# A change to a kernel

A Trainium2 kernel in Tile. Each change is traced through the code before it is run; then its result is given, and at the end why.

## The inputs

From the reference program:

~~~python
D_MODEL = 1024
BATCH = 1
SEQ = 1024
DEPTH = 1
GRID_W = 64
CTX_LEN = 256
EPS = 1e-6
SSD_HEADS = 16
SSD_HEAD_DIM = 64
SSD_INNER = SSD_HEADS * SSD_HEAD_DIM
SSD_GROUPS = 2
SSD_HPG = SSD_HEADS // SSD_GROUPS
SSD_STATE = 128
SSD_CONV = 3
SSD_CHUNK = 128
BC_WIDTH = SSD_GROUPS * SSD_STATE
XBC_WIDTH = SSD_INNER + 2 * BC_WIDTH
DA_HEADS = 4
DA_QK_DIM = 64
DA_V_DIM = 2 * DA_QK_DIM
DA_INNER = DA_HEADS * DA_V_DIM
Q_BLOCK = 128
ROPE_BASE = 10000.0
ROPE_AXIS_DIM = DA_QK_DIM // 2
MIX_WIDTH = SSD_INNER + DA_INNER
SPLITS = (SSD_INNER,
          SSD_INNER + XBC_WIDTH,
          SSD_INNER + XBC_WIDTH + 2 * SSD_HEADS,
          SSD_INNER + XBC_WIDTH + 2 * SSD_HEADS + DA_INNER,
          SSD_INNER + XBC_WIDTH + 2 * SSD_HEADS + 2 * DA_INNER)
IN_WIDTH = SPLITS[-1] + DA_INNER
D_FF = 2816
FFN_CONV = 3
kernel_name = 'hybrid_ssd_diffattn_dit_block'
F32 = jnp.float32
_first_inputs = setup_inputs
~~~

The reference program's inputs, by name, type and shape:

~~~text
x: float32 [1, 1024, 1024]
c: float32 [1, 1024]
ctx: float32 [1, 256, 1024]
c_ctx: float32 [1024]
w_mod: float32 [1, 1024, 6144]
b_mod: float32 [1, 6144]
norm1_g: float32 [1, 1024]
w_in: float32 [1, 1024, 4128]
conv_w: float32 [1, 3, 1536]
conv_b: float32 [1, 1536]
a_log: float32 [1, 2, 16]
dt_bias: float32 [1, 2, 16]
d_skip: float32 [1, 2, 16]
ssd_norm_g: float32 [1, 1024]
lam_q1: float32 [1, 64]
lam_k1: float32 [1, 64]
lam_q2: float32 [1, 64]
lam_k2: float32 [1, 64]
subln_g: float32 [1, 128]
w_out: float32 [1, 1536, 1024]
norm2_g: float32 [1, 1024]
w_up: float32 [1, 1024, 5632]
ffn_conv_w: float32 [1, 3, 2816]
ffn_conv_b: float32 [1, 2816]
w_down: float32 [1, 2816, 1024]
final_g: float32 [1024]
~~~

## The kernel

This version passes the check below. Parts that the changes do not touch are left out, as marked.

~~~python
import math
from contextlib import ExitStack
import numpy as np
import concourse.bass as bass
import concourse.tile as tile
from concourse import mybir
F32 = mybir.dt.float32
F32R = mybir.dt.float32r
AF = mybir.ActivationFunctionType
ALU = mybir.AluOpType
AX = mybir.AxisListType
PSUM = bass.MemoryType.PSUM
DRAM = bass.MemoryType.DRAM
P = 128
D = 1024
KT = D // P
SEQ = 1024
CTX = 256
TOK = SEQ + CTX
NT = TOK // P
CT = CTX // P
NL = SEQ // P
NH = 16
HD = 64
INNER = 1024
NG = 2
NS = 128
DA_H = 4
QK = 64
VD = 128
FF = 2816
NJ = FF // P
EPS = 1e-6
LAM_INIT = 0.8 - 0.6 * math.exp(-0.3 * 0)
GRID_W = 64
A_FILL = 0.9
# ... lines 37 to 44 stand in the diff
G_BUFS = 3
HB_BUFS = 2
Z_BUFS = 2
T_BUFS = 2
S_COST = 3.4
M_COST = 1.2
G_LONG = 3.3
G_A = 1.1
G_B = 2.3
N_EARLY = 2
E_B22 = "gvgv"
E_S1 = "vvvv"
E_T1 = "vvvv"
E_S3 = "vvvv"
E_S2 = "vvvv"
E_T2 = "vvvv"
E_T3 = "vvvv"
E_S4 = "gvgg"
# ... lines 63 to 71 left out
def r32(ap):
    return ap.bitcast(F32)
class Prog:
    def __init__(self, tc, io, dbg=None):
        self.tc, self.nc, self.io, self.dbg = tc, tc.nc, io, dbg or {}
        self.pin = False
    def pool(self, es, name, bufs=1, side="left", space=None):
        kw = dict(name=name, bufs=bufs, reuse_waits="tile")
        if space is not None:
            kw["space"] = space
        if space is None:
            kw["side"] = side
        if space is DRAM:
            kw.pop("reuse_waits")
        return es.enter_context(self.tc.tile_pool(**kw))
    def stat_pool(self, es, name, bufs):
        p = self.pool(es, name, bufs, space=PSUM)
        return lambda n: p.tile([P, 512], F32, tag="st", name=n)
    def split(self, hi, lo, src, lo_eng=None):
        nc = self.nc
        nc.scalar.copy(hi, src)
        (lo_eng or nc.vector).tensor_tensor(out=lo, in0=src, in1=hi, op=ALU.subtract)
    def load_w(self, src, kt=KT, w=P, gain=None):
        nc, wp = self.nc, self.wp
        raw = wp.tile([P, kt, w], F32, tag="raw", bufs=self.w_raw, name="w_raw")
        hi = wp.tile([P, kt, w], F32R, tag="hi", bufs=self.w_split, name="w_hi")
        lo = wp.tile([P, kt, w], F32R, tag="lo", bufs=self.w_split, name="w_lo")
        nc.sync.dma_start(raw, src)
        if gain is not None:
            nc.gpsimd.tensor_tensor(out=raw, in0=raw, in1=gain.unsqueeze(2).broadcast_to([P, kt, w]), op=ALU.mult)
        self.split(hi, lo, raw, nc.gpsimd)
        return hi, lo
    def pe(self, ins):
        if self.pin:
            self.tc.keep_in_program_order(ins)
        return ins
    def mm(self, out, lhsT, rhs, start=True, stop=True):
        self.pe(self.nc.tensor.matmul(out, lhsT=lhsT, rhs=rhs, start=start, stop=stop))
    def mm3(self, out, lhs, rhs, first, last):
        self.mm(out, lhs[0], rhs[0], first, False)
        self.mm(out, lhs[1], rhs[0], False, False)
        self.mm(out, lhs[0], rhs[1], False, last)
    def dense(self, out, w, xhi, xlo, t0, n):
        kt = w[0].shape[1]
        for k in range(kt):
            self.mm3(out, (w[0][:, k, :], w[1][:, k, :]),
                     (xhi[:, k, t0:t0 + n], xlo[:, k, t0:t0 + n]), k == 0, k == kt - 1)
    def col_sums(self, sp, pp, src):
        *_, part = self.col_sum_steps(sp, pp, src, len(src))
        return part
    def col_sum_steps(self, sp, pp, src, n):
        nc = self.nc
        for i, s in enumerate(src):
# ... lines 125 to 127 left out
            yield
            if i == 0:
                ps = pp("cs_ps")
            j = i % 4
            self.pe(nc.tensor.matmul(ps[32 * j:32 * j + 32, :m], lhsT=self.ones[:, :32], rhs=sq[:, :m], start=i < 4,
                                     stop=i >= n - 4, tile_position=(0, 32 * j)))
        part = sp.tile([P, 512], F32, name="part", bufs=1)
        nc.scalar.copy(part[:, :m], ps[:, :m])
        yield part[:, :m]
    def col_rstd(self, sp, pp, part, n_feat, s0=None):
        nc = self.nc
        nb = part.shape[-1] // P
        ps = pp("cr_ps")
        rhs = self.inv32[:, 0:2] if s0 is None else self.gsel
        w = 2 if s0 is None else 4
        for b in range(nb):
            self.mm(ps[:, b * w:b * w + w], part[:, b * P:(b + 1) * P], rhs)
        rs = sp.tile([P, 4, w], F32, name="rcol", bufs=2)
        rs = rs[:, :nb, :]
        ms = ps[:, :nb * w].rearrange("p (b w) -> p b w", w=w)
        if s0 is None:
            nc.scalar.activation(rs, ms, AF.Sqrt, bias=self.eps[:, 0:1], scale=1.0 / n_feat)
        else:
            nc.vector.tensor_tensor(out=rs, in0=s0, in1=s0, op=ALU.mult)
            nc.vector.tensor_scalar_mul(rs, rs, n_feat * EPS)
            nc.vector.tensor_tensor(out=rs, in0=ms, in1=rs, op=ALU.add)
            nc.scalar.activation(rs, rs, AF.Sqrt, scale=1.0 / n_feat)
        nc.vector.reciprocal(out=rs, in_=rs)
        return rs
    def bcast_cols(self, sp, pp, rs, h):
        nc = self.nc
        dg = sp.tile([P, 4, P], F32, name="dg", bufs=self.dg_bufs)
        nb = rs.shape[1]
        for b in range(nb):
            nc.vector.tensor_scalar_mul(dg[:, b, :], self.ident, rs[:, b, h:h + 1])
        ps = pp("bc_ps")
        ps = ps[:, :nb * P]
        self.mm(ps, self.ones, dg[:, :nb, :].rearrange("p b t -> p (b t)"))
        return ps
    def rstd_steps(self, sp, pp, src, n, n_feat, out=None):
        for part in self.col_sum_steps(sp, pp, src, n):
            yield
        rs = self.col_rstd(sp, pp, part, n_feat)
        yield
        bc = self.bcast_cols(sp, pp, rs, 0)
        if out is None:
            out = sp.tile([P, 512], F32, name="rs", bufs=2)
        out = out[:, :bc.shape[-1]]
        self.nc.scalar.copy(out, bc)
        yield out
    def token_rstd(self, sp, pp, src, n_feat):
        *_, out = self.rstd_steps(sp, pp, src, len(src), n_feat)
        return out
    def build(self):
        with ExitStack() as es:
# ... lines 183 to 191 stand in the diff
            self.pin, self.rest = True, False
            at = self.attention(att)
            z = self.zproj(hw)
            self.run(at, z, A_FILL, False)
            hw.close()
            sd = self.ssd(ssd)
            self.run(at, sd, B_FILL, True)
            self.pin = False
            att.close()
            e_pa.close()
            def ssd_rest():
                self.rest = True
                for _ in sd:
                    pass
                ssd.close()
            with ExitStack() as e:
                self.mixffn(e, ssd_rest, e_pm)
    def run(self, at, filler, fill, drain):
        debt = 0.0
        for tile_no, gap in at:
            debt += fill * gap
            while debt > 0:
                cost = next(filler, None)
                if cost is None:
# ... lines 216 to 219 left out
    def consts(self, es):
        nc, io = self.nc, self.io
        cp = self.cp = self.pool(es, "cp")
        self.dp = self.pool(es, "dp", space=DRAM)
        self.w_raw, self.w_split = 2, 3
        self.sq_bufs = self.dg_bufs = 2
        def ld(name, shape, src=None, eng=None):
            t = cp.tile(shape, F32, name="c_" + name)
            (eng or nc.gpsimd).dma_start(t, io[name] if src is None else src)
            return t
        self.cc = cp.tile([P, KT, 2], F32, name="cc")
        nc.scalar.dma_start(self.cc[:, :, 0], io["c_col"])
        nc.scalar.dma_start(self.cc[:, :, 1], io["cctx_col"])
        self.masks = ld("masks", [P, 3, P], eng=nc.scalar)
        self.ident, self.tri_f, self.tri_b = (self.masks[:, i, :] for i in range(3))
# ... lines 235 to 237 left out
        nc.vector.tensor_reduce(out=self.gsel, in_=self.ident.rearrange("p (g r) -> p g r", r=32), axis=AX.X, op=ALU.add)
# ... lines 239 to 243 left out
        self.bmod = ld("bmod", [P, 48])
        self.g1 = ld("g1", [P, KT])
# ... lines 246 to 253 left out
        bc = lambda n: io[n].broadcast_to([P, 32])
        self.alog = ld("alog", [P, 32], bc("alog"))
        self.dtb = ld("dtb", [P, 32], bc("dtb"))
        self.dsk = ld("dskp", [P, 2, NH], io["dskp"].broadcast_to([P, 2, NH]))
        lamv = self.lamv = cp.tile([P, 4, QK], F32, name="lamv")
        for i, n in enumerate(("lq1", "lk1", "lq2", "lk2")):
            nc.gpsimd.dma_start(lamv[:, i, :], io[n].broadcast_to([P, QK]))
        self.sc = cp.tile([P, KT, 2], F32, name="sc")
        nc.scalar.activation(self.sc, self.cc, AF.Silu)
        self.s0 = cp.tile([P, NL, DA_H], F32, name="s0")
        self.modc = cp.tile([P, 2, 16], F32, name="modc")
        self.modl = cp.tile([P, 32], F32, name="modl")
        self.amod = cp.tile([P, 2, KT], F32, name="amod")
        self.vd = self.dp.tile([DA_H, 2, P, NT, VD], F32R, name="vd")
        self.qd = self.dp.tile([2, 4, 2, 2, 32, SEQ], F32R, name="qd")
        self.kd = self.dp.tile([2, 4, 2, 2, 32, TOK], F32R, name="kd")
        self.xtok = self.dp.tile([NT, P, INNER], F32, name="xtok")
        self.btok = self.dp.tile([NT, P, NG * NS], F32, name="btok")
        self.bt = self.dp.tile([NG, P, SEQ], F32, name="bt")
        self.ct = self.dp.tile([NG, P, SEQ], F32, name="ct")
        self.zt = self.dp.tile([KT, P, SEQ], F32, name="zt")
        self.gd = self.dp.tile([NL, NG, P, 8, P], F32, name="gd")
        self.hbd = self.dp.tile([NT, P, INNER], F32, name="hbd")
        self.yd = self.dp.tile([KT, P, SEQ], F32, name="yd")
        self.od = self.dp.tile([DA_H, P, SEQ], F32, name="od")
        self.x1d = self.dp.tile([KT, P, SEQ], F32, name="x1d")
        self.gf_d = self.dp.tile([NJ, P, SEQ], F32, name="gf_d")
        self.atd = self.dp.tile([2, P, P], F32, name="atd")
    def consts_late(self):
        nc, cp = self.nc, self.cp
        for t in (self.convw, self.convb, self.gs):
            nc.vector.tensor_scalar_mul(t, t, 0.5)
        self.aneg = cp.tile([P, 32], F32, name="aneg")
        nc.scalar.activation(self.aneg, self.alog, AF.Exp)
        nc.vector.tensor_scalar_mul(self.aneg, self.aneg, -1.0)
        self.dsum = self.dsk[:, 0, :]
        nc.vector.tensor_add(self.dsum, self.dsum, self.dsk[:, 1, :])
        self.subg8 = cp.tile([P, 1], F32, name="subg8")
        nc.vector.tensor_scalar_mul(self.subg8, self.subg, 1.0 - LAM_INIT)
        lj = cp.tile([P, 2, QK], F32, name="lj")
        ls = cp.tile([P, 2], F32, name="ls")
        for i in range(2):
            nc.vector.tensor_tensor(out=lj[:, i, :], in0=self.lamv[:, 2 * i, :], in1=self.lamv[:, 2 * i + 1, :], op=ALU.mult)
        nc.vector.tensor_reduce(out=ls, in_=lj, axis=AX.X, op=ALU.add)
        nc.scalar.activation(ls, ls, AF.Exp)
        self.nlam = cp.tile([P, 1], F32, name="nlam")
        nc.vector.tensor_sub(self.nlam, ls[:, 1:2], ls[:, 0:1])
        nc.vector.tensor_scalar_add(self.nlam, self.nlam, -LAM_INIT)
    def startup(self, es):
        nc, io = self.nc, self.io
        self.hlp = self.pool(es, "hl", side="right")
        hl = self.hl = [self.hlp.tile([P, KT, SEQ], F32R, name=f"hl{i}") for i in range(2)]
        self.hc_es = ExitStack()
# ... lines 307 to 383 stand in the diff
        raw = self.vwp.tile([P, KT, 272], F32, name="vraw", bufs=1)
        w = [self.vwp.tile([P, KT, 272], F32R, name=f"vw{i}", bufs=2) for i in range(2)]
        nc.sync.dma_start(raw, self.io["wV"][half])
        self.split(w[0], w[1], raw, nc.gpsimd)
        self.vws.append(w)
        return w
# ... lines 390 to 396 stand in the diff
    def decay_prep(self, gp, c, g):
        nc = self.nc
        i, r0 = c + CT, c * NH + g * 8
        R = gp.tile([P, 2, 8, P], F32, name="R", bufs=2)
        for d in range(2):
            nc.sync.dma_start(R[:, d], self.atd[d][r0:r0 + 8].unsqueeze(0).broadcast_to([P, 8, P]))
            a_s = self.acum[:, d, i, g * 8:g * 8 + 8].unsqueeze(2).broadcast_to([P, 8, P])
            nc.gpsimd.tensor_tensor(out=R[:, d], in0=R[:, d], in1=a_s, op=ALU.add)
        nc.vector.tensor_tensor(out=R[:, 0], in0=R[:, 0], in1=R[:, 1], op=ALU.max)
        nc.scalar.activation(R[:, 0], R[:, 0], AF.Exp, scale=-1.0)
        for o, d, tri in ((1, 0, self.tri_f), (0, 1, self.tri_b)):
            for h in range(8):
                dt = self.dtt[:, d, i, g * 8 + h:g * 8 + h + 1]
                nc.vector.scalar_tensor_tensor(out=R[:, o, h, :], in0=R[:, 0, h, :], scalar=dt, in1=tri,
# ... lines 411 to 423 stand in the diff
                if ctx:
                    pc = pp.tile([P, 512], F32, tag="sm", name="pc")
                    self.dense(pc[:, :CTX], w, *hc, 0, CTX)
                for t in range(2):
                    self.dense(pl[:, t * 512:(t + 1) * 512], w, *hl, t * 512, 512)
# ... lines 429 to 461 stand in the diff
            prep = iter([(c, g) for c in range(NL) for g in range(NG)])
            gp = self.pool(e, "gpp")
            with ExitStack() as e2:
                rp = self.pool(e2, "rp", 2)
                cs = rp.tile([P, 2, SEQ], F32, bufs=1, name="cs")
                nc.sync.dma_start(cs, io["rope"])
                for pair in range(2):
                    for u0, ctx, dst in ((U_K, True, self.kd), (U_Q, False, self.qd)):
                        (ca, la), (cb, lb) = unit(u0 + 2 * pair, ctx), unit(u0 + 2 * pair + 1, ctx)
                        def put(ab, r, t0, n):
                            hi = rp.tile([P, 512], F32R, name="rhi", bufs=3)
                            lo = rp.tile([P, 512], F32R, name="rlo", bufs=3)
                            if ctx:
                                self.split(hi[:, :n], lo[:, :n], r)
                            else:
                                nc.scalar.mul(hi[:, :n], r, QK ** -0.5)
                                nc.vector.scalar_tensor_tensor(out=lo[:, :n], in0=r, scalar=QK ** -0.5, in1=hi[:, :n],
                                                               op0=ALU.mult, op1=ALU.subtract)
                            for s, t in ((0, hi), (1, lo)):
                                nc.sync.dma_start(r32(dst[pair, :, s, ab, :, t0:t0 + n]), r32(t[:, :n]))
                        if ctx:
                            put(0, ca[:, :CTX], 0, CTX)
                            put(1, cb[:, :CTX], 0, CTX)
                        base = CTX if ctx else 0
                        for t in range(2):
                            sl = slice(t * 512, (t + 1) * 512)
                            cos, sin = cs[:, 0, sl], cs[:, 1, sl]
                            tm = [rp.tile([P, 512], F32, name=f"tm{i}") for i in range(4)]
                            for o, a, c in ((0, la, cos), (1, lb, sin), (2, lb, cos), (3, la, sin)):
                                nc.vector.tensor_tensor(out=tm[o], in0=a[:, sl], in1=c, op=ALU.mult)
                            nc.gpsimd.tensor_tensor(out=tm[0], in0=tm[0], in1=tm[1], op=ALU.subtract)
                            nc.gpsimd.tensor_tensor(out=tm[2], in0=tm[2], in1=tm[3], op=ALU.add)
                            put(0, tm[0], base + t * 512, 512)
                            put(1, tm[2], base + t * 512, 512)
                        if pair == 0 and ctx:
                            self.dt_prep(pp)
                        else:
                            for _ in range(4):
                                self.decay_prep(gp, *next(prep))
            for a in prep:
                self.decay_prep(gp, *a)
            with ExitStack() as e2:
                cvp = self.pool(e2, "cv", 2)
                def to_tok(u, y):
                    st = cvp.tile([P, NT, P], F32, name="st")
                    for i0 in range(0, NT, 4):
                        n = min(4, NT - i0)
                        pt = pp.tile([P, 4, P], F32, tag="tr", name="ptr")
                        for i in range(n):
                            nc.tensor.transpose(pt[:, i, :], y[:, (i0 + i) * P:(i0 + i + 1) * P], self.ident)
                        nc.any.tensor_copy(out=st[:, i0:i0 + n, :], in_=pt[:, :n, :])
# ... lines 513 to 516 left out
                    nc.sync.dma_start(dst.rearrange("t p f -> p t f"), st)
                prev = None
                for u in range(12):
                    ctx = u < U_C
                    pc, pl = unit(u, ctx)
                    if prev:
                        to_tok(*prev)
                    y = cvp.tile([P, TOK], F32, bufs=4, name="y")
                    prev = (u, y) if ctx else None
                    for ps, o, n in ((pc, 0, CTX), (pl, CTX, SEQ)):
                        if ps is None:
                            continue
                        ys = y[:, o:o + n]
                        nc.scalar.activation(ys, ps[:, :n], AF.Identity, bias=self.convb[:, u:u + 1],
                                             scale=self.convw[:, 1, u:u + 1])
                        nc.vector.scalar_tensor_tensor(out=ys[:, 1:], in0=ps[:, 0:n - 1], scalar=self.convw[:, 0, u:u + 1],
                                                       in1=ys[:, 1:], op0=ALU.mult, op1=ALU.add)
                        nc.vector.scalar_tensor_tensor(out=ys[:, :n - 1], in0=ps[:, 1:n], scalar=self.convw[:, 2, u:u + 1],
                                                       in1=ys[:, :n - 1], op0=ALU.mult, op1=ALU.add)
                        th = cvp.tile([P, SEQ], F32, name="th")
                        nc.scalar.activation(th[:, :n], ys, AF.Tanh)
                        nc.vector.scalar_tensor_tensor(out=ys, in0=th[:, :n], scalar=1.0, in1=ys, op0=ALU.add, op1=ALU.mult)
# ... lines 539 to 544 stand in the diff
        self.ea = self.acum
        nc.scalar.activation(self.ea, self.acum, AF.Exp)
        nc.vector.tensor_add(self.modl, self.modl, self.bmod[:, 16:48])
        self.gate2, self.shift3, self.gate5 = self.modl[:, 0:8], self.modl[:, 8:16], self.modl[:, 24:32]
        self.a2 = cp.tile([P, KT], F32, name="a2")
        nc.vector.scalar_tensor_tensor(out=self.a2, in0=self.modl[:, 16:24], scalar=1.0, in1=self.g2,
                                       op0=ALU.add, op1=ALU.mult)
    def dt_prep(self, pp):
        nc, cp = self.nc, self.cp
        dt = self.dtt
        SH = [P, 2, NT, NH]
        bias = self.dtb.rearrange("p (d h) -> p d h", d=2).unsqueeze(2).broadcast_to(SH)
        an = self.aneg.rearrange("p (d h) -> p d h", d=2).unsqueeze(2).broadcast_to(SH)
        with ExitStack() as e:
            tp = self.pool(e, "dtp")
            t = [tp.tile(SH, F32, name=f"dt{i}") for i in range(4)]
            v = nc.vector
            v.tensor_tensor(out=dt, in0=dt, in1=bias, op=ALU.add)
# ... lines 563 to 567 left out
            v.tensor_tensor(out=t[1], in0=t[0], in1=t[1], op=ALU.mult)
            v.tensor_tensor(out=t[2], in0=t[1], in1=t[1], op=ALU.mult)
            v.tensor_scalar_mul(t[3], t[2], 1.0 / 17)
            for c in (15, 13, 11, 9, 7, 5, 3):
                v.scalar_tensor_tensor(out=t[3], in0=t[3], scalar=1.0 / c, in1=t[2], op0=ALU.add, op1=ALU.mult)
            v.scalar_tensor_tensor(out=t[3], in0=t[3], scalar=1.0, in1=t[1], op0=ALU.add, op1=ALU.mult)
            v.tensor_scalar_max(dt, dt, 0.0)
            v.scalar_tensor_tensor(out=dt, in0=t[3], scalar=2.0, in1=dt, op0=ALU.mult, op1=ALU.add)
            self.acum = cp.tile(SH, F32, name="acum")
            da, acum, atot = t[0], self.acum, t[2]
            v.tensor_tensor(out=da, in0=dt, in1=an, op=ALU.mult)
            self.dte = cp.tile(SH, F32, name="dte")
            self.cd = cp.tile(SH, F32, name="cd")
            for d, tri in ((0, self.tri_f), (1, self.tri_b)):
                for lhs, o in ((tri, acum), (self.ones, atot)):
                    ps = pp.tile([P, 512], F32, tag="tr", name="psd")
                    nc.tensor.matmul(ps[:, :160], lhsT=lhs, rhs=da[:, d].rearrange("p t h -> p (t h)"), start=True, stop=True)
                    v.tensor_copy(o[:, d].rearrange("p t h -> p (t h)"), ps[:, :160])
                ps = pp.tile([P, 512], F32, tag="tr", name="psa")
                nc.tensor.matmul(ps[:, :P], lhsT=da[:, d, CT:, :].rearrange("p t h -> p (t h)"), rhs=tri, start=True, stop=True)
# ... lines 588 to 592 left out
            v.tensor_tensor(out=self.dte, in0=self.dte, in1=dt, op=ALU.mult)
            nc.scalar.activation(self.cd, atot, AF.Exp)
    def zproj(self, es):
        nc = self.nc
        zp = self.pool(es, "zp", 2, side="right")
        for u in range(KT):
            w = self.load_w(self.io["wU"][U_Z + u])
            for t in range(2):
                p = self.pm.tile([P, 512], F32, tag="mm", name="pz")
                sl = slice(t * 512, (t + 1) * 512)
                for k in range(KT):
                    self.mm3(p, (w[0][:, k, :], w[1][:, k, :]), (self.hl[0][:, k, sl], self.hl[1][:, k, sl]),
                             k == 0, k == KT - 1)
                    if k < KT - 1:
                        yield 0.65
                zo = zp.tile([P, 512], F32, name="zo")
                nc.scalar.activation(zo, p, AF.Tanh, scale=0.5)
                nc.vector.scalar_tensor_tensor(out=zo, in0=zo, scalar=1.0, in1=p, op0=ALU.add, op1=ALU.mult)
                nc.sync.dma_start(self.zt[u][:, sl], zo)
                yield 0.65
    def attention(self, es):
        nc = self.nc
        ap = self.pool(es, "ap", 2)
        heads = {}
        def load_head(h):
            pair, hh = divmod(h, 2)
            S, K = [], []
            for c in range(2):
                hc = 2 * hh + c
                s = ap.tile([P, SEQ], F32R, name="S")
                nc.sync.dma_start(r32(s), r32(self.qd[pair, hc].rearrange("a b r t -> (a b r) t")))
                k2 = []
                for part in range(2):
                    kt = ap.tile([P, TOK], F32R, name=f"K{part}")
                    for dup in range(2):
                        nc.sync.dma_start(r32(kt[dup * 64:(dup + 1) * 64, :]),
                                          r32(self.kd[pair, hc, part].rearrange("b r t -> (b r) t")))
                    k2.append(kt)
                S.append(s), K.append(k2)
            v = []
            for s in range(1 if h >= F32_FROM else 2):
                vt = ap.tile([P, NT, VD], F32R, name=f"V{s}")
                nc.sync.dma_start(r32(vt), r32(self.vd[h, s]))
                v.append(vt)
            return S, K, v
        def scores(n, c, st):
            h, qt = divmod(n, NL)
            S, K, _ = heads[h]
            sc = self.pa.tile([P, TOK], F32, tag="sc", name="sc", bufs=1)
            for o, w in ((0, 512), (512, 512), (1024, 256)):
                for i in range(2):
                    self.mm(sc[:, o:o + w], S[c][:, qt * P:(qt + 1) * P], K[c][i][:, o:o + w], i == 0, i == 1)
            et = ap.tile([P, TOK], F32, name="et", bufs=3)
            acc = self.s0[:, qt, h:h + 1] if c == 0 else st[:, 4:5]
            nc.vector.tensor_reduce(out=st[:, c:c + 1], in_=sc, axis=AX.X, op=ALU.max, negate=True)
            nc.scalar.activation(et, sc, AF.Exp, bias=st[:, c:c + 1], accum_out=acc)
            return et
        def weigh(n, st, ex):
            h, qt = divmod(n, NL)
            nc.vector.reciprocal(out=st[:, 5:6], in_=st[:, 4:5])
            nc.vector.scalar_tensor_tensor(out=st[:, 6:7], in0=st[:, 5:6], scalar=self.nlam[:, 0:1],
                                           in1=self.s0[:, qt, h:h + 1], op0=ALU.mult, op1=ALU.mult)
            nc.vector.scalar_tensor_tensor(out=ex[0], in0=ex[1], scalar=st[:, 6:7], in1=ex[0], op0=ALU.mult, op1=ALU.add)
            return ex[0]
        def transpose(n, w, wt, gi):
            m = 4 if gi < 2 else 2
            tr = self.pa.tile([P, 4, P], F32, tag="tr", name="tr")
            for i in range(m):
                kt = gi * 4 + i
                self.pe(nc.tensor.transpose(tr[:, i, :], w[:, kt * P:(kt + 1) * P], self.ident))
            qi = n % 2
            hi, lo = (t[:, :m, qi * P:(qi + 1) * P] for t in wt[gi])
            if n // NL >= F32_FROM:
                (nc.scalar.copy if WT_ENG[gi] == "a" else nc.vector.tensor_copy)(r32(hi), tr[:, :m, :])
            else:
                self.split(hi, lo, tr[:, :m, :])
        def values(n, wt):
            h, qt = divmod(n, NL)
            v = heads[h][2]
            po = self.pa.tile([P, 512], F32, tag="tr", name="po")
            for kt in range(NT):
                g, i = divmod(kt, 4)
                if h >= F32_FROM:
                    self.mm(po[:, :256], r32(v[0][:, kt, :]), r32(wt[g][0][:, i, :]), kt == 0, kt == NT - 1)
                    continue
                self.mm3(po[:, :256], (v[0][:, kt, :], v[1][:, kt, :]), (wt[g][0][:, i, :], wt[g][1][:, i, :]),
                         kt == 0, kt == NT - 1)
            oo = ap.tile([P, 256], F32, name="oo")
            nc.scalar.copy(oo, po[:, :256])
            nc.sync.dma_start(self.od[h][:, (qt - 1) * P:(qt + 1) * P], oo)
        n_all = DA_H * NL
        wt, done, prev = None, None, None
        for n in range(n_all + 2):
            if n < n_all:
                if n % NL == 0:
                    heads[n // NL] = load_head(n // NL)
                if n == 0:
                    yield n, FIRST_GAP
                st = ap.tile([P, 8], F32, name="stat", bufs=4)
                e0 = scores(n, 0, st)
            if done is not None:
# ... lines 694 to 696 left out
            else:
                long = True
                yield n, G_LONG if n < n_all else 2.0
            if prev is not None:
                m, pst, pex = prev
                w = weigh(m, pst, pex)
            if n < n_all:
                e1 = scores(n, 1, st)
            if prev is not None:
                if m % 2 == 0:
                    wt = [[ap.tile([P, 4, 256], F32R, name=f"wt{s}", bufs=4) for s in range(2)] for _ in range(3)]
                for gi in range(2):
                    transpose(m, w, wt, gi)
                yield n, G_A if long else G_B
                transpose(m, w, wt, 2)
                if m % 2 == 1:
                    done = (m, wt)
                yield n, G_A if long else G_B
            prev = (n, st, [e0, e1]) if n < n_all else None
    def ssd(self, es):
        nc = self.nc
        sp = self.pool(es, "sp", 2, side="right")
        def bc_h(t, d, i):
            return t[:, d, i, :].unsqueeze(2).broadcast_to([P, NH, HD])
# ... lines 721 to 728 left out
        def state_prep(d, i, xt):
            xw = sp.tile([P, INNER], F32, name="xw")
            nc.gpsimd.tensor_tensor(out=h3(xw), in0=h3(xt), in1=bc_h(self.dte, d, i), op=ALU.mult)
            return xw
        def state(d, i, prev, xw, bt):
            hn = sp.tile([P, INNER], F32, name="H0" if d == 0 else "hb", bufs=2 if d == 0 else HB_BUFS)
            if prev is not None:
                nc.gpsimd.tensor_tensor(out=h3(hn), in0=h3(prev), in1=bc_h(self.cd, d, i), op=ALU.mult)
            for g in range(NG):
                sl = slice(g * 512, (g + 1) * 512)
                s = self.pm.tile([P, 512], F32, tag="mm", name="s")
                self.mm(s, bt[:, g * NS:(g + 1) * NS], xw[:, sl])
                if prev is None:
                    nc.vector.tensor_copy(hn[:, sl], s)
                else:
                    nc.vector.tensor_tensor(out=hn[:, sl], in0=hn[:, sl], in1=s, op=ALU.add)
            return hn
        def bwd(i):
            xt, bt = load_tok(i)
            xw = state_prep(1, i, xt)
            def go():
# ... lines 750 to 752 left out
                yield S_COST
            return go
        def fwd(i, tok):
            xt, bt = tok or load_tok(i)
            xw = state_prep(0, i, xt)
            def go():
                self.Hf = state(0, i, self.Hf, xw, bt)
                yield S_COST
            return go
        chunk = {}
        def main(c, g):
            i, cs, ks = c + CT, slice(c * P, (c + 1) * P), slice(4 * g, 4 * g + 4)
# ... lines 765 to 776 left out
            nc.sync.dma_start(zc, self.zt[ks, :, cs].rearrange("k p t -> p k t"))
            G = sp.tile([P, 8, P], F32, name="G", bufs=G_BUFS)
            nc.sync.dma_start(G, self.gd[c, g])
            def go():
                xg = slice(g * 512, (g + 1) * 512)
                e = [{"p": nc.gpsimd, "d": nc.vector}[x] for x in (ENG_R if self.rest else ENG_B)]
                if g == 0:
                    ps = self.pm.tile([P, NG, P], F32, tag="mm", name="scs")
                    for gg in range(NG):
                        self.mm(ps[:, gg, :], bl[:, gg, :], cl[:, gg, :])
                    sc = sp.tile([P, NG, P], F32, name="sc")
                    nc.scalar.copy(sc, ps)
                    chunk[c, "s"] = sc
                    yield M_COST * 0.44
                nc.vector.tensor_tensor(out=G, in0=G, in1=chunk[c, "s"][:, g, :].unsqueeze(1).broadcast_to([P, 8, P]),
                                        op=ALU.mult)
                ts = []
                for d, st in ((0, self.Hf), (1, hb)):
                    po = self.pm.tile([P, 512], F32, tag="mm", name="yo")
                    self.mm(po, cl[:, g, :], st[:, xg])
                    t = sp.tile([P, 8, HD], F32, name=f"t{d}", bufs=T_BUFS)
                    if e[d] is nc.gpsimd:
                        nc.scalar.copy(t.rearrange("p h d -> p (h d)"), po)
                    src = t if e[d] is nc.gpsimd else h3(po)
                    e[d].tensor_tensor(out=t, in0=src, in1=self.ea[:, d, i, 8 * g:8 * g + 8].unsqueeze(2)
                                       .broadcast_to([P, 8, HD]), op=ALU.mult)
# ... lines 803 to 819 left out
        def finish():
            yg, zc, ks, cs, e = late.pop(0)
            pt = self.pm.tile([P, 4, P], F32, tag="mm", name="yt")
# ... lines 823 to 832 left out
        late = []
# ... lines 834 to 850 left out
    def mixffn(self, es, ssd_rest, e_pm):
        nc, io = self.nc, self.io
# ... lines 853 to 856 left out
        self.wp, self.w_split = self.pool(e_o, "wo"), 2
        p2 = self.stat_pool(e_p2, "mop", 3)
# ... lines 859 to 893 left out
        sp = self.pool(e_mx, "mx", 2, side="right")
# ... lines 895 to 912 left out
        st = bank = lambda name: pu.tile([P, 512], F32, tag="b", name=name)
        tpool = [self.pool(es, "tp0", 4)]
        wp = self.pool(es, "wu")
# ... lines 916 to 922 left out
        def parts(src, lo_eng=None):
            kt = src.shape[1]
            hi, lo = (wp.tile([P, 4, P], F32R, name=n, bufs=3)[:, :kt, :] for n in ("whi", "wlo"))
# ... lines 926 to 933 left out
        def mix(t, ysr, each, half=lambda: None):
            ys, rs = ysr
            for dt in range(KT):
                raw = raw_w(io["wO"][dt][:, 0:8, :])
                p = bank("pb")
                for c in range(2):
                    ks = slice(4 * c, 4 * c + 4)
# ... lines 941 to 963 left out
        def each1(dt):
# ... lines 965 to 967 left out
            rs = step(n2[0])
# ... lines 969 to 976 left out
        class Unit:
# ... lines 978 to 996 left out
            def p2(u, keep=False):
# ... lines 998 to 1001 left out
            def add(u, name, in0, in1):
# ... lines 1003 to 1050 left out
        rs = step(n2[1])
# ... lines 1052 to 1115 left out
        xs = [[], []]
# ... lines 1117 to 1122 left out
        for t in range(2):
# ... lines 1124 to 1131 left out
            for dt in range(KT):
# ... lines 1133 to 1136 left out
                for b in range(nblk):
# ... lines 1138 to 1143 left out
                    if t and dt == 0 and b < 3:
                        rs = step(fn[0])
# ... lines 1146 to 1215 left out
def kernel(**inputs):
# ... lines 1217 to 1220 left out
    io = {n: nc.dram_tensor(n, a.shape, mybir.dt.from_np(a.dtype), kind="ExternalInput").ap() for n, a in arrays.items()}
    io["outT"] = nc.dram_tensor("outT", (KT, P, SEQ), F32, kind="ExternalOutput").ap()
# ... lines 1223 to 1227 left out
~~~

## The check

Each version is built for the chip and then run in the instruction-level simulator with its race detector on. The run must end, and the outputs must be finite and agree with the reference within bounds. A version can fail by a data race, a semaphore race, a deadlock, NaN or inf, wrong values, a read of memory that it has not written, or a refusal by the build. The simulator fills memory that was never written with NaN and refuses most reads of bytes that still belong to an earlier tile. Tile gives a tile its slot at its first write; tiles of one tag take their slots in the order in which the code first writes them, while other ready work may be reordered; a deadlock over slots is found when the kernel is built.

## Change 1, to the kernel above

~~~diff
--- before.py
+++ after.py
@@ -37,8 +37,11 @@
 ENG_B = "ppppdp"
 ENG_R = "pdppdp"
 LAG = 1
+M_RATE = 2, 1
 WM_BUFS = 4
-N_PRE = 4
+N_PRE = 5
+LATE0 = 6
+LATE_N = 4
 F32_FROM = 2
 WT_ENG = "aad"
 AHEAD = 1
@@ -183,9 +186,8 @@
             self.consts(es)
             hw, att, ssd = ExitStack(), ExitStack(), ExitStack()
             self.startup(hw)
-            self.wp = self.pool(hw, "wp", side="right")
             with ExitStack() as e:
-                self.inproj(e)
+                self.inproj(e, hw)
             e_pm, e_pa = ExitStack(), ExitStack()
             self.pm = self.pool(e_pm, "pm", 3, space=PSUM)
             self.pa = self.pool(e_pa, "pa", 2, space=PSUM)
@@ -307,77 +309,92 @@
         hcp = self.pool(self.hc_es, "hc")
         hc = self.hc = [hcp.tile([P, KT, CTX], F32R, name=f"hc{i}") for i in range(2)]
         self.vw_es, self.vps_es = ExitStack(), ExitStack()
-        self.vps = self.pool(self.vps_es, "vps", 4, space=PSUM)
+        self.vps = self.pool(self.vps_es, "vps", 5, space=PSUM)
         self.vwp, self.vws = self.pool(self.vw_es, "vwp"), []
-        with ExitStack() as e:
-            sp = self.pool(e, "st", 2, side="right")
-            pp = self.pool(e, "stp", 1, space=PSUM)
-            p2 = self.stat_pool(e, "stq", 2)
-            xc = sp.tile([P, KT, CTX], F32, bufs=1, name="xc")
-            nc.sync.dma_start(xc, io["ctxT"])
-            xl = sp.tile([P, KT, SEQ], F32, bufs=1, name="xl")
-            for t in range(2):
-                for k in range(0, KT, 4):
-                    sl = (slice(None), slice(k, k + 4), slice(t * 512, (t + 1) * 512))
-                    nc.sync.dma_start(xl[sl], io["xT"][sl])
-            parts = ((1, xc, hc, 0, CTX), (0, xl, hl, 0, 512), (0, xl, hl, 512, 512))
-            def mod_mm(g):
-                pm = pp.tile([P, 256], F32, name="pm")
-                nc.vector.memset(pm, 0.0)
-                for k in range(KT):
-                    wm = sp.tile([P, D], F32, bufs=WM_BUFS, name="wm")
-                    nc.sync.dma_start(wm, io["wmA"][g, k])
-                    for j in range(4):
-                        nc.tensor.matmul(pm[32 * j:32 * j + 2, :], lhsT=self.sc[:, k, :],
-                                         rhs=wm[:, j * 256:(j + 1) * 256], start=k == 0, stop=k == KT - 1,
-                                         tile_position=(0, 32 * j))
-                return pm
-            def mod(g, pm):
-                msb = sp.tile([P, 256], F32, bufs=1, name="msb")
-                nc.vector.tensor_copy(msb, pm)
-                pt = pp.tile([P, 2, P], F32, name="pt")
-                for b in range(2):
-                    nc.tensor.transpose(pt[:, b, :], msb[:, b * P:(b + 1) * P], self.ident)
-                for v in range(2):
-                    pick = lambda t: t.rearrange("p (s g q b) -> p s g q b", s=2, g=2, q=2)[:, :, g]
-                    for s in range(2):
-                        nc.vector.tensor_tensor(
-                            out=pick(self.modc[:, v, :])[:, s],
-                            in0=pt.rearrange("p b (s q r) -> p s q b r", s=2, q=2)[:, s, :, :, v],
-                            in1=pick(self.bmod[:, 0:16])[:, s], op=ALU.add)
-                    ks = slice(4 * g, 4 * g + 4)
-                    nc.vector.scalar_tensor_tensor(out=self.amod[:, v, ks], in0=self.modc[:, v, 8 + 4 * g:12 + 4 * g],
-                                                   scalar=1.0, in1=self.g1[:, ks], op0=ALU.add, op1=ALU.mult)
-            def normed(x, t0, n):
-                rs = self.token_rstd(sp, p2, [x[:, k, t0:t0 + n] for k in range(KT)], D)
-                for k in range(KT):
-                    xs = x[:, k, t0:t0 + n]
-                    (nc.gpsimd if k % 3 == 2 else nc.vector).tensor_tensor(out=xs, in0=xs, in1=rs, op=ALU.mult)
-            def modulated(g):
-                for v, x, (hi, lo), t0, n in parts:
-                    for k in range(4 * g, 4 * g + 4):
-                        xa = x[:, k, t0:t0 + n]
-                        nc.vector.tensor_scalar(out=xa, in0=xa, scalar1=self.amod[:, v, k:k + 1],
-                                                scalar2=self.modc[:, v, k:k + 1], op0=ALU.mult, op1=ALU.add)
-                        self.split(hi[:, k, t0:t0 + n], lo[:, k, t0:t0 + n], xa, nc.gpsimd if k % 2 else nc.vector)
-            for v, x, h, t0, n in parts:
-                normed(x, t0, n)
-            pm = mod_mm(0)
-            w = self.load_v(0)
-            mod(0, pm)
-            modulated(0)
-            pm = mod_mm(1)
-            self.pvs = [self.vps.tile([P, 512], F32, name="pv") for _ in range(N_PRE)]
-            for i in range(N_PRE):
-                self.v_part(i, w, 0)
-            mod(1, pm)
-            modulated(1)
-        self.consts_late()
-    def v_part(self, i, w, k0):
+        self.st_es, wm_es = ExitStack(), ExitStack()
+        sp = self.pool(self.st_es, "st", 2, side="right")
+        p2 = self.stat_pool(self.st_es, "stq", 2)
+        xl = sp.tile([P, KT, SEQ], F32, bufs=1, name="xl")
+        mp = self.pool(wm_es, "wm", side="right")
+        pp = self.pool(wm_es, "stp", 1, space=PSUM)
+        xc = mp.tile([P, KT, CTX], F32, name="xc")
+        nc.sync.dma_start(xc, io["ctxT"])
+        def load_x(t):
+            for k in range(0, KT, 4):
+                sl = (slice(None), slice(k, k + 4), slice(t * 512, (t + 1) * 512))
+                nc.sync.dma_start(xl[sl], io["xT"][sl])
+        parts = ((1, xc, hc, 0, CTX), (0, xl, hl, 0, 512), (0, xl, hl, 512, 512))
+        srcs = [[x[:, k, t0:t0 + n] for k in range(KT)] for v, x, h, t0, n in parts]
+        load_x(0)
+        def mod_mm(g):
+            pm = pp.tile([P, 256], F32, tag="m", name="pm")
+            nc.vector.memset(pm, 0.0)
+            for k in range(KT):
+                wm = mp.tile([P, D], F32, bufs=WM_BUFS, name="wm")
+                self.wm_load = nc.sync.dma_start(wm, io["wmA"][g, k])
+                for j in range(4):
+                    nc.tensor.matmul(pm[32 * j:32 * j + 2, :], lhsT=self.sc[:, k, :],
+                                     rhs=wm[:, j * 256:(j + 1) * 256], start=k == 0, stop=k == KT - 1,
+                                     tile_position=(0, 32 * j))
+            return pm
+        def mod(g, pm):
+            msb = mp.tile([P, 256], F32, name="msb")
+            nc.vector.tensor_copy(msb, pm)
+            pt = pp.tile([P, 2, P], F32, tag="m", name="pt")
+            for b in range(2):
+                nc.tensor.transpose(pt[:, b, :], msb[:, b * P:(b + 1) * P], self.ident)
+            for v in range(2):
+                pick = lambda t: t.rearrange("p (s g q b) -> p s g q b", s=2, g=2, q=2)[:, :, g]
+                for s in range(2):
+                    nc.vector.tensor_tensor(
+                        out=pick(self.modc[:, v, :])[:, s],
+                        in0=pt.rearrange("p b (s q r) -> p s q b r", s=2, q=2)[:, s, :, :, v],
+                        in1=pick(self.bmod[:, 0:16])[:, s], op=ALU.add)
+                ks = slice(4 * g, 4 * g + 4)
+                nc.vector.scalar_tensor_tensor(out=self.amod[:, v, ks], in0=self.modc[:, v, 8 + 4 * g:12 + 4 * g],
+                                               scalar=1.0, in1=self.g1[:, ks], op0=ALU.add, op1=ALU.mult)
+        def scaled(i, rs):
+            for k, xs in enumerate(srcs[i]):
+                (nc.gpsimd if k % 3 == 2 else nc.vector).tensor_tensor(out=xs, in0=xs, in1=rs, op=ALU.mult)
+        def modulated(g, i):
+            v, x, (hi, lo), t0, n = parts[i]
+            for k in range(4 * g, 4 * g + 4):
+                xa = x[:, k, t0:t0 + n]
+                nc.vector.tensor_scalar(out=xa, in0=xa, scalar1=self.amod[:, v, k:k + 1],
+                                        scalar2=self.modc[:, v, k:k + 1], op0=ALU.mult, op1=ALU.add)
+                self.split(hi[:, k, t0:t0 + n], lo[:, k, t0:t0 + n], xa, nc.gpsimd if k % 2 else nc.vector)
+        def late():
+            for rs in self.rstd_steps(sp, p2, srcs[2], KT, D):
+                yield
+            scaled(2, rs)
+            modulated(0, 2)
+            yield
+            modulated(1, 2)
+            yield
+        for i in range(2):
+            scaled(i, self.token_rstd(sp, p2, srcs[i], D))
+        pm = mod_mm(0)
+        w = self.load_v(0)
+        mod(0, pm)
+        modulated(0, 0)
+        modulated(0, 1)
+        pm = mod_mm(1)
+        with self.tc.issue_after(self.wm_load.ins):
+            self.load_v(1)
+            load_x(1)
+        self.pvs = {(0, i): self.vps.tile([P, 512], F32, name="pv") for i in range(N_PRE)}
+        for i in range(N_PRE):
+            self.v_part(0, i, 0)
+        mod(1, pm)
+        modulated(1, 0)
+        modulated(1, 1)
+        wm_es.close()
+        self.late = late()
+    def v_part(self, half, i, k0):
         h = self.hc if i < CT else self.hl
-        t0 = (i if i < CT else i - CT) * P
+        w, t0 = self.vws[half], (i if i < CT else i - CT) * P
         for k in range(k0, k0 + 4):
-            self.mm3(self.pvs[i][:, :272], (h[0][:, k, t0:t0 + P], h[1][:, k, t0:t0 + P]),
+            self.mm3(self.pvs[half, i][:, :272], (h[0][:, k, t0:t0 + P], h[1][:, k, t0:t0 + P]),
                      (w[0][:, k, :], w[1][:, k, :]), k == 0, k == KT - 1)
     def load_v(self, half):
         nc = self.nc
@@ -390,7 +407,7 @@
     def mod_rest(self, mp, scb, c):
         nc = self.nc
         wt = mp.tile([P, D], F32, bufs=2, name="wt")
-        nc.sync.dma_start(wt, self.io["wmB"][c])
+        self.wm_load = nc.sync.dma_start(wt, self.io["wmB"][c])
         jk = mp.tile([P, D], F32, bufs=1, name="jk")
         nc.vector.scalar_tensor_tensor(out=jk, in0=wt, scalar=1.0, in1=scb, op0=ALU.mult, op1=ALU.mult,
                                        accum_out=self.modl[:, c:c + 1])
@@ -411,13 +428,17 @@
                                                op0=ALU.mult, op1=ALU.mult)
         nc.gpsimd.tensor_tensor(out=R[:, 0], in0=R[:, 0], in1=R[:, 1], op=ALU.add)
         nc.sync.dma_start(self.gd[c, g], R[:, 0])
-    def inproj(self, es):
+    def inproj(self, es, e_wp):
         nc, io, dp = self.nc, self.io, self.dp
         hl, hc = self.hl, self.hc
         es.callback(self.hc_es.close)
-        with ExitStack() as e:
+        with ExitStack() as e, ExitStack() as e_mp:
             mod_i = iter(range(32))
+            def mods(n):
+                for c, _ in zip(mod_i, range(n)):
+                    self.mod_rest(mp, scb, c)
             def unit(u, ctx=True):
+                mods(M_RATE[1])
                 w = self.load_w(io["wU"][u])
                 pl = pp.tile([P, SEQ], F32, tag="lat", name="lat")
                 pc = None
@@ -429,33 +450,39 @@
                 return pc, pl
             dtt = self.dtt = self.cp.tile([P, 2, NT, NH], F32, name="dtt")
             with ExitStack() as e2:
-                vw = self.pool(e2, "vw", 1)
-                mp = self.pool(e2, "mp")
-                scb = mp.tile([P, D], F32, name="scb")
-                nc.gpsimd.dma_start(scb, io["c_row"].broadcast_to([P, D]))
-                nc.scalar.activation(scb, scb, AF.Silu)
-                for half in range(2):
-                    w = self.vws[half] if half < len(self.vws) else self.load_v(half)
-                    plain = 2 * half >= F32_FROM
-                    vst = [vw.tile([P, NT, 256], F32R, name=f"vst{i}") for i in range(2)]
-                    for i in range(NT):
-                        if len(self.pvs) <= i:
-                            self.pvs.append(self.vps.tile([P, 512], F32, name="pv"))
-                            self.v_part(i, w, 0)
-                        self.v_part(i, w, 4)
-                        pv = self.pvs[i]
-                        if plain:
-                            nc.scalar.copy(r32(vst[0][:, i, :]), pv[:, :256])
-                        else:
-                            self.split(vst[0][:, i, :], vst[1][:, i, :], pv[:, :256])
-                        nc.vector.tensor_copy(dtt[:, half, i, :], pv[:, 256:272])
-                        for m in (next(mod_i, None), next(mod_i, None)):
-                            if m is not None:
-                                self.mod_rest(mp, scb, m)
-                    self.pvs = []
-                    for hh in range(2):
-                        for s in range(1 if plain else 2):
-                            nc.sync.dma_start(r32(self.vd[2 * half + hh, s]), r32(vst[s][:, :, hh * VD:(hh + 1) * VD]))
+                vw = self.pool(e2, "vw", 3)
+                n_early = CT + NL // 2
+                order = [(half, i) for r in (range(n_early), range(n_early, NT)) for half in range(2) for i in r]
+                for n, (half, i) in enumerate(order):
+                    if n == 2 * n_early:
+                        for _ in self.late:
+                            pass
+                        self.st_es.close()
+                        self.consts_late()
+                        self.wp = self.pool(e_wp, "wp", side="right")
+                        mp = self.pool(e_mp, "mp", side="right")
+                        scb = mp.tile([P, D], F32, name="scb")
+                        nc.gpsimd.dma_start(scb, io["c_row"].broadcast_to([P, D]))
+                        nc.scalar.activation(scb, scb, AF.Silu)
+                    if (half, i) not in self.pvs:
+                        self.pvs[half, i] = self.vps.tile([P, 512], F32, name="pv")
+                        self.v_part(half, i, 0)
+                    self.v_part(half, i, 4)
+                    if LATE0 <= n < 2 * n_early:
+                        for _ in range(LATE_N):
+                            next(self.late, None)
+                    pv = self.pvs.pop((half, i))
+                    vst = [vw.tile([P, 256], F32R, name=f"vst{s}") for s in range(1 if 2 * half >= F32_FROM else 2)]
+                    if len(vst) == 1:
+                        nc.scalar.copy(r32(vst[0]), pv[:, :256])
+                    else:
+                        self.split(*vst, pv[:, :256])
+                    nc.vector.tensor_copy(dtt[:, half, i, :], pv[:, 256:272])
+                    for s, v in enumerate(vst):
+                        nc.sync.dma_start(r32(self.vd[2 * half:2 * half + 2, s, :, i, :].rearrange("h p v -> p h v")),
+                                          r32(v.rearrange("p (h v) -> p h v", h=2)))
+                    if n >= 2 * n_early:
+                        mods(M_RATE[0])
             self.vw_es.close()
             self.vps_es.close()
             pp = self.pool(e, "ip", 2, space=PSUM)
@@ -539,6 +566,7 @@
                     if u >= U_B:
                         g = (u - U_B) % 2
                         nc.sync.dma_start((self.bt if u < U_C else self.ct)[g], y[:, CTX:])
+            mods(32)
             self.mod_finish()
     def mod_finish(self):
         nc, cp = self.nc, self.cp
~~~

### Trace

1. The hunks, in diff order.
 - Constants: `M_RATE = 2, 1`, `N_PRE` goes from 4 to 5, and `LATE0 = 6`, `LATE_N = 4` are new.
 - `build`: the pool `wp` is no longer opened here, and `inproj(e, hw)` receives the stack for it.
 - `startup`: `vps` goes from 4 to 5 banks. `st` and `stq` outlive the function, and a new `wm` pool and `stp` (one tag "m", one buffer) close at its end. The second half of `xl` is loaded under `issue_after` and processed by a generator `late`. `pvs` becomes a dict. `consts_late` moves out.
 - `mod_rest`: the DMA handle is kept in `self.wm_load`.
 - `inproj`: new helper `mods(n)`, a new (half, i) order, `vst` per token tile, smaller DMAs into `vd`, and `mp` and `wp` opened at n == 12. `mods` is called in the V loop, in `unit`, and once before `mod_finish`.

2. PSUM banks in startup. `vps` takes 5, `stq` takes 2 and `stp` takes 1 because `pm` and `pt` share tag "m". The sum is 8, and the Trainium skill's PSUM page gives 8 banks per partition. It fits exactly.

3. Does the single "m" slot lock up? The first writes run pm(0), pt(0), pm(1), pt(1). pt(0) needs pm(0) released, and the last reader of pm(0) is `nc.vector.tensor_copy(msb, pm)`, which comes before the transposes that write pt(0). pm(1) is first written by the memset in `mod_mm(1)`, called after `mod(0, pm)`, whose vector instructions read pt(0). The chain runs forward only, so no cycle arises.

4. `issue_after(self.wm_load.ins)`. The handle is the load of `wmA[1, 7]`. The block's sync DMAs are the `vraw` load of half 1 and two `xl` loads. Could the `wmA` load depend on any of them? It needs a `wm` slot, freed by the matmuls on earlier `wm` tiles, and those need `pm` and `self.sc`. None of these touches `xl[:, :, 512:]` or `vws[1]`. The edge is acyclic. The `vraw` slot (one buffer) is freed by the split of half 0, also earlier.

5. Order of the V loop. `n_early` = 2 + 4 = 6. Trips n = 0..5 are half 0, i = 0..5; n = 6..11 are half 1, i = 0..5; n = 12..15 are half 0, i = 6..9; n = 16..19 are half 1, i = 6..9. The largest early token offset is (5 - 2) * 128 = 384, ending at 512, and `modulated(0, 1)` with `modulated(1, 1)` fill columns 0..511. The preloaded parts (0,0)..(0,4) use k = 0..3, filled by `modulated(0, 0)` and `modulated(0, 1)`.

6. Is the late half ready at n = 12? `rstd_steps` yields 8 + 1 + 1 + 1 = 11 times and `late` adds two yields, 13 in all. Trips 6..11 offer 24 calls, and `for _ in self.late: pass` drains any rest. So `hl` columns 512..1023 are written in program order before (0,6) reads them. The `xl` half it reads came from `load_x(1)`.

7. The `pv` ring. Five tiles are live after startup. At n = 5 the key (0,5) is absent, so a sixth tile takes the slot of (0,0), whose split and `dtt` copy are already issued. At n = 19 the same holds. No slot is required by an instruction ahead of its release.

8. Pool nesting. `wm_es` closes `stp` and `wm`, opened after `stq` and `st`, so the order is last in, first out. At n = 12 `st_es` closes, leaving `hl` on the right; then `wp` goes into `hw` and `mp` into `e_mp`. `e_mp` closes before `e`, and `wp` remains under `zp`. Space on the right is 64 + 32 + 16 KiB, and the left gains nothing: `vst` shrinks from 20 KiB to 6. The later rope section has `hc` 16, `gpp` 16, `rp` about 36 and `dtp` 6 KiB, roughly 186 KiB plus a small `cp`, below the roughly 208 KiB usable. The SBUF page of the Trainium skill supplies that limit.

9. The `vd` store. `self.vd[2*half:2*half+2, s, :, i, :]` is [2, 128, 128], rearranged to p h v, and the source is [128, 256] viewed as [128, 2, 128]. Shapes agree, and the SBUF side keeps partitions in dim 0. For half 1 one `vst` is stored at s = 0, and `load_head` reads only one part for h >= 2. Covered.

10. `consts_late` now runs at n = 12. Its results `aneg`, `nlam`, `subg8`, halved `convw` are read in `dt_prep`, the convolution, attention and `mixffn`, all after. Nothing in trips 0..11 reads them.

11. The helper `for c, _ in zip(mod_i, range(n)): self.mod_rest(mp, scb, c)`. Which columns does it reach? `mod_i = iter(range(32))` is a shared iterator and is the first argument of `zip`. For n = 2: zip takes 0 and pairs it with 0, takes 1 and pairs it with 1, then takes 2 from `mod_i` and only then finds `range(2)` exhausted. The value 2 is consumed and never handed to the body.
 - n = 12: columns 0, 1 written, 2 lost. n = 13: 3, 4 written, 5 lost. A middle trip, n = 15: 9, 10 written, 11 lost. n = 19: 21, 22 written, 23 lost. Eight calls consume 24 values.
 - Units with `mods(1)`: the first writes 24 and loses 25, then 26 with 27 lost, 28 with 29 lost, 30 with 31 lost.
 - Later calls, `mods(32)` included, find `mod_i` empty.

12. Could the lost columns be written elsewhere? `self.modl = cp.tile([P, 32], F32, name="modl")` is followed by no memset in the printed `consts`. The only printed writer is `accum_out=self.modl[:, c:c + 1]`, one column per call. So twelve columns, 2, 5, 8, 11, 14, 17, 20, 23, 25, 27, 29 and 31, receive nothing. The removed code used `next(mod_i, None)`, which loses none.

13. The first reader is `nc.vector.tensor_add(self.modl, self.modl, self.bmod[:, 16:48])` in `mod_finish`, over all 32 columns. It reads bytes nothing has written. `cp` stays open from the beginning, so the bytes hold the simulator's NaN fill. The sums go on into `gate2`, `shift3`, `a2` and `gate5`, so the NaN would also reach the output if that read were let through.

14. Weighing. Banks, slots, order of the late half, pool nesting and DMA shapes close. The dropped columns are certain on every schedule, since the loss happens while the program is traced. The forecast is a failure at the read of never-written `modl` columns in `mod_finish`; NaN in the output is the second name for the same fault.

Verdict before the run: it reads memory that it has not written, or goes out of bounds (chance of passing: 3 in 100).

### Result

The version read memory that it had not written, or went out of bounds.

~~~text
RuntimeError: Attempt to read data for sbuf tensor modl_109 (id: 29) accessed memory that's partially uninitialized
~~~

## Trying a fix

Step 11 found this fault: `modl_109` in the message is the tile `modl`, partially uninitialized because `mods` drops twelve of its 32 columns. A repair must bound each call without taking a value it discards, so the order inside `zip` is the place.

~~~diff
--- before.py
+++ after.py
@@ -436,5 +436,5 @@
             mod_i = iter(range(32))
             def mods(n):
-                for c, _ in zip(mod_i, range(n)):
+                for _, c in zip(range(n), mod_i):
                     self.mod_rest(mp, scb, c)
             def unit(u, ctx=True):
~~~

With `range(n)` first, `zip` stops before it touches `mod_i`. Trips 12 to 19 write columns 0 to 15, the first sixteen of the twenty units write 16 to 31, and `mods(32)` finds nothing left. Twelve more `mod_rest` calls use the same `wt` and `jk` slots, inside the life of `mp`, so no space is added. The remaining risk is a second fault in the moved pools or the late half that the first one hid; it weighs little. Chance of passing: 88 in 100.

The patched version passed the check.

The pass confirms that the reordered `zip` cures the fault: all 32 columns are computed before `mod_finish` reads them. It does not prove any hunk alone, and the patched version was not run on a chip. No order is added beyond the work of the twelve restored columns, and no part of the change is given up. `next(mod_i, None)` with a test for `None` inside `mods` should serve as well (not run).

## Why change 1 failed

Python's `zip` draws from its arguments left to right and drops what it has drawn when a later one runs out, so a shared iterator must not stand before the bound where the item dropped is still needed. The rule comes from the language. The old kernel was protected by `next(mod_i, None)`.

A chip would be harmed: by the code, twelve modulation columns would hold leftover bytes plus bias and reach the gates, shift and scale (not run).

The trace in hindsight. Step 11 decided it, and its twelve lost columns recount correctly; step 13 names the likely reader. One claim is too wide. Step 12 says "The only printed writer is" the `accum_out` line, but `tensor_add(self.modl, ...)` in `mod_finish` also writes `modl`; it reads those columns first, so the conclusion stands. Step 8 cannot be closed fully from the print, because parts of `consts` are left out and `cp` was guessed small. The pass of the patched version settles that space, together with the bank count, slot order and pool nesting of steps 2 to 8, as far as the check goes. Step 13's NaN path was not reached.

To carry over. Where a change draws a counted batch from a shared iterator with `zip`, check which argument is drawn first: with the shared iterator first, each full batch loses the item after it, if one is left, so list the indices reached against every column later read.
